# A change to a kernel

A Trainium2 kernel in Tile. Each change is traced through the code before it is run; then its result is given, and at the end why.

## The inputs

From the reference program:

~~~python
D_MODEL = 2048
BATCH = 1
SEQ = 512
DEPTH = 1
N_META = 16
CONV_W = D_MODEL // 2
N_CONV_GROUPS = 16
CONV_K = 3
RWKV_W = D_MODEL // 2
HEAD_N = 64
N_RWKV_HEADS = RWKV_W // HEAD_N
DECAY_LORA = 96
AAA_LORA = 96
GATE_LORA = 256
D_FF = 5632
FFN_K = 3
RMS_EPS = 1e-6
GN_EPS = 64e-5
DECAY_SCALE = math.exp(-0.5)
CONV_COLS = 3 * CONV_W
RWKV_COLS = 3 * RWKV_W + DECAY_LORA + AAA_LORA + GATE_LORA
IN_COLS = CONV_COLS + RWKV_COLS
kernel_name = "hymba_conv_rwkv7_hybrid_layer"
_drawn_inputs = setup_inputs
def setup_inputs(seed: int = 0) -> dict:
    key = jax.random.key(seed)
    ks = jax.random.split(key, 24)
    f32 = jnp.float32
    nrm = lambda k, shape, s: jax.random.normal(k, shape, f32) * s
    d = D_MODEL
    return {
        "x": nrm(ks[0], (BATCH, SEQ, d), 1.0),
        "meta_tokens": nrm(ks[1], (N_META, d), 1.0),
        "g_pre_mix": 1.0 + nrm(ks[2], (d,), 0.05),
        "w_in": nrm(ks[3], (d, IN_COLS), d ** -0.5),
        "conv_w": nrm(ks[4], (CONV_K, CONV_W), CONV_K ** -0.5),
        "mu_rwkv": jax.random.uniform(ks[5], (RWKV_COLS,), f32, 0.1, 0.9),
        "w_decay_up": nrm(ks[6], (DECAY_LORA, RWKV_W), 0.1 * DECAY_LORA ** -0.5),
        "w0": nrm(ks[7], (RWKV_W,), 0.5) - 0.5,
        "a_up": nrm(ks[8], (AAA_LORA, RWKV_W), 0.1 * AAA_LORA ** -0.5),
        "a0": nrm(ks[9], (RWKV_W,), 0.1),
        "g_up": nrm(ks[10], (GATE_LORA, RWKV_W), GATE_LORA ** -0.5),
        "k_k": 0.85 + nrm(ks[11], (RWKV_W,), 0.05),
        "k_a": 1.0 + nrm(ks[12], (RWKV_W,), 0.05),
        "r_k": nrm(ks[13], (N_RWKV_HEADS, HEAD_N), 0.1),
        "ln_x_w": 1.0 + nrm(ks[14], (RWKV_W,), 0.05),
        "ln_x_b": nrm(ks[15], (RWKV_W,), 0.02),
        "w_out": nrm(ks[16], (CONV_W + RWKV_W, d), (CONV_W + RWKV_W) ** -0.5),
        "g_post_mix": 1.0 + nrm(ks[17], (d,), 0.05),
        "g_pre_ffn": 1.0 + nrm(ks[18], (d,), 0.05),
        "w_gate_up": nrm(ks[19], (d, 2 * D_FF), d ** -0.5),
        "conv_ffn": nrm(ks[20], (FFN_K, D_FF), FFN_K ** -0.5),
        "w_down": nrm(ks[21], (D_FF, d), D_FF ** -0.5),
        "g_post_ffn": 1.0 + nrm(ks[22], (d,), 0.05),
    }
def setup_inputs(seed=0):
    import zlib
    import numpy as np
    out = dict(_drawn_inputs(seed))
    spreads = {}
    factors = {'w_decay_up': 8.0,
     'a_up': 3.415,
     'a0': 2.672,
     'k_k': 8.0,
     'ln_x_w': 3.116,
     'ln_x_b': 7.673}
    for name, (base, spread) in spreads.items():
        noise = np.random.default_rng([zlib.crc32(name.encode()), seed]).standard_normal(out[name].shape)
        drawn = base * np.exp(spread * noise) if base else spread * noise
        out[name] = __import__('jax').numpy.asarray(drawn.astype(out[name].dtype))
    for name, factor in factors.items():
        out[name] = (out[name] * factor).astype(out[name].dtype)
    return out
~~~

## The kernel

This version passes the check below. Parts that the changes do not touch are left out, as marked.

~~~python
import math
import concourse.bass as bass
import concourse.tile as tile
from concourse import mybir
F32 = mybir.dt.float32
F32R = mybir.dt.float32r
AF = mybir.ActivationFunctionType
ALU = mybir.AluOpType
AX = mybir.AxisListType
PSUM = bass.MemoryType.PSUM
DRAM = bass.MemoryType.DRAM
D = 2048
SEQ = 512
META = 16
L = SEQ + META
KT = D // 128
CW = 1024
NP = 8
C = 32
NC = 17
LP = NC * C
T0 = META - 2
TY = L - T0
FF = 5632
NF = FF // 128
GF = 4
NG = NF // GF
EPS = 1e-6
# ... lines 29 to 32 left out
for _n, _w in (("g_pre", KT), ("mu", 28), ("w0", NP), ("a0", NP), ("k_k", NP), ("k_a", NP), ("r_k", NP),
               ("lnw", NP), ("lnb", NP), ("conv_w", 3 * NP), ("g_post", KT), ("g_ffn", KT),
# ... lines 35 to 37 left out
T_WD, T_AD, T_GD, T_K, T_R, T_V, T_CC, T_CH, T_CB = 0, 1, 2, 4, 12, 20, 28, 36, 44
NT_IN = 52
KORD = (0, 1, 2, 3, 4, 5, 6, 8, 9, 10, 11, 12, 13, 14, 15, 7)
HP = 2000
HW = 258
HA = 264
D1, D2, D3, F3 = 1.8, 1.92, 2.05, 0.8
NS, NSE, NDE, ND, SD = 3.0, 3.42, 8.0, 8.15, 19.28
PD1, PD2, PD3 = 4.69, 14.27, 1.82
ID, LD, PO, FC = 37.04, 4.5, 7.0, 0.68
# ... lines 48 to 54 stand in the diff
    nc = tc.nc
    V, S, G, PE, SP = nc.vector, nc.scalar, nc.gpsimd, nc.tensor, nc.sync
    from contextlib import ExitStack
    ctx = ExitStack()
    cp = ctx.enter_context(tc.tile_pool(name="cp", bufs=1))
    ap = ctx.enter_context(tc.tile_pool(name="ap", bufs=1))
    wp = ctx.enter_context(tc.tile_pool(name="wp", bufs=2))
    mp = ctx.enter_context(tc.tile_pool(name="mp", bufs=2, space=PSUM))
    dp = ctx.enter_context(tc.tile_pool(name="dp", bufs=1, space=DRAM))
    par = cp.tile([128, NCOL], F32, name="par")
    SP.dma_start(par[:, :KT], I["par"][:, :KT])
# ... lines 66 to 68 left out
    S.activation(out=z0, in_=z0, func=AF.Copy, scale=1.0)
    omu = cp.tile([128, 28 + NP], F32, name="omu")
    def pc(n, i):
        return par[:, COLS[n] + i:COLS[n] + i + 1]
    if ysp is None:
        ysp = dp.tile([KT, 128, TY], F32, name="ysp")
    def wload(src, into=None):
        raw = wp.tile([128, 2 * HW], F32, name="raw", bufs=3)[:, :512]
        SP.dma_start(raw, src)
        hi, lo = into or (wp.tile([128, 512], F32R, name="whi", bufs=3), wp.tile([128, 512], F32R, name="wlo", bufs=3))
        S.copy(hi, raw)
        V.tensor_tensor(out=lo, in0=raw, in1=hi.bitcast(F32), op=ALU.subtract)
        return hi, lo
    def gemm(src, mov, spans, first=None, into=None, kept=None, parts=1):
        for ku in range(KT // 4):
            if kept is not None:
                hi, lo = kept[ku]
            else:
                hi, lo = wload(src[ku], into and into[ku]) if ku or first is None else first
            for k4 in range(4):
                k = ku * 4 + k4
                ws = slice(k4 * 128, k4 * 128 + 128)
                xh, xl = mov[k]
                for pi, (w, x) in enumerate(((hi, xh), (hi, xl), (lo, xh))):
                    for o, a, b in spans:
                        PE.matmul(o, w[:, ws], x[:, a:b], start=(k == 0 and pi == 0),
                                  stop=(k == KT - 1 and pi == 2))
                    if pi == 2 or parts == 3:
                        yield
    def run(g):
        for _ in g:
            pass
    def split(x, hi, lo, scale=None):
        if scale is None:
            S.copy(hi, x)
            V.tensor_tensor(out=lo, in0=x, in1=hi.bitcast(F32), op=ALU.subtract)
        else:
            S.activation(out=hi, in_=x, func=AF.Copy, scale=scale)
            V.scalar_tensor_tensor(out=lo, in0=x, scalar=scale, in1=hi.bitcast(F32), op0=ALU.mult, op1=ALU.subtract)
    def a_tiles(k, n):
        hi = ap.tile([128, L], F32R, name=f"ahi{k}")
        lo = ap.tile([128, L], F32R, name=f"alo{k}")
        return hi[:, :n], lo[:, :n]
    def rsqrt_guess(m, r, q):
        S.activation(out=r, in_=m, func=AF.Abs_reciprocal_sqrt)
        S.activation(out=q, in_=r, func=AF.Square)
        V.tensor_tensor(out=q, in0=m, in1=q, op=ALU.mult)
    def rms(ss, r, m, q, psp, tag, pb=2, eps=None):
        n = r.shape[-1]
        ps = psp.tile([128, 512], F32, name="psn", tag=tag, bufs=pb)[:, :n]
        for i, x in enumerate(ss):
            PE.matmul(ps, ones, x, start=(i == 0), stop=(i == len(ss) - 1))
        if eps is None:
            V.tensor_scalar(out=m, in0=ps, scalar1=1.0 / D, scalar2=EPS, op0=ALU.mult, op1=ALU.add)
        else:
            V.scalar_tensor_tensor(out=m, in0=ps, scalar=1.0 / D, in1=eps, op0=ALU.mult, op1=ALU.add)
        rsqrt_guess(m, r, q)
        V.tensor_scalar(out=q, in0=q, scalar1=-0.5, scalar2=1.5, op0=ALU.mult, op1=ALU.add)
        V.tensor_tensor(out=r, in0=r, in1=q, op=ALU.mult)
    HL = ((0, 264), (264, 528))
    HY = ((0, 258), (258, TY))
    with tc.tile_pool(name="p1", bufs=1) as p1, tc.tile_pool(name="aux", bufs=2, space=PSUM) as aux, \
            tc.tile_pool(name="st", bufs=2, space=PSUM) as stp, tc.manual_schedule(engines={mybir.EngineType.PE}):
# ... lines 132 to 143 left out
        ss = []
        for k in range(KT):
            xr = p1.tile([128, LP], F32, name="krv"[k % 3], bufs=2)[:, :L]
# ... lines 147 to 156 left out
            if k == 0:
                first = wload(I["w_in"][0][0])
            hi, lo = a_tiles(k, L)
            split(xr, hi, lo, pc("g_pre", k))
            xs.append((hi, lo))
            sq = p1.tile([128, LP], F32, name=("sg", "al", "t1", "t2", "t3", "Pi")[k if k < 2 else 2 + k % 4])[:, :L]
# ... lines 163 to 168 left out
        def inproj(t, halves, into=None):
            ps = mp.tile([128, 2, 512], F32, name="mps")
# ... lines 171 to 226 left out
                m, q = p1.tile([128, LP], F32, name="t1"), p1.tile([128, LP], F32, name="t2")
# ... lines 228 to 246 left out
        def lora(P, n):
# ... lines 248 to 250 left out
            raw, hi, lo = p1.tile([128, 256], F32, name="lr")[:, :m], w[:, :m], w[:, 512:512 + m]
# ... lines 252 to 254 left out
            for k in range(m // 128):
                x, ws = lox[n + k], slice(128 * k, 128 * k + 128)
                terms += [(hi[:, ws], x[0]), (hi[:, ws], x[1]), (lo[:, ws], x[0])]
            o = p1.tile([128, L], F32, name="lo")
# ... lines 259 to 275 left out
        def prep(P):
# ... lines 277 to 298 left out
            t1 = p1.tile([128, LP], F32, name="t1")
# ... lines 300 to 304 left out
            x = parts(t1, rtile("t3"), rtile("t2"))
            yield 0, PD1
            t2 = p1.tile([128, LP], F32, name="t2")
            for a, b, ps in blocksum(x):
                V.tensor_scalar(out=t2[:, a:b], in0=ps, scalar1=1e-24, scalar2=None, op0=ALU.max)
            t3 = p1.tile([128, LP], F32, name="t3")
# ... lines 311 to 325 left out
            br = p1.tile([128, LP], F32, name="t3")
            V.scalar_tensor_tensor(out=br[:, :L], in0=r[:, :L], scalar=pc("r_k", P), in1=k[:, :L], op0=ALU.mult, op1=ALU.mult)
            x = parts(br, rtile("t1"), rtile("t2"))
# ... lines 329 to 383 left out
        def inverse(s):
# ... lines 385 to 390 left out
            H = C // 2
            tb = p1.tile([128, 2 * C * C + C], F32, name="tb")[:NQ]
            bb, tt = tb[:, :C * C + C], tb[:, C * C:]
# ... lines 394 to 490 left out
        def head_norm(P, tags):
            def room(i, dtype=F32):
                return p1.tile([128, L if tags[i] == "lo" else LP], dtype, name=tags[i])
# ... lines 494 to 509 left out
            t1 = room(1)
# ... lines 511 to 513 left out
            t2 = room(2)
# ... lines 515 to 517 left out
            t3 = room(3)
# ... lines 519 to 522 left out
                bv = p1.tile([128, L], F32, name="lo")
# ... lines 524 to 526 left out
                g = p1.tile([128, L], F32, name="lo")
# ... lines 528 to 545 left out
            u = p1.tile([128, TY], F32, name="lo")
# ... lines 547 to 563 left out
        for P in range(NP):
# ... lines 565 to 570 left out
            if p:
# ... lines 572 to 576 left out
                else:
                    task(("last", 0), head_norm(P - 1, ("sg", "t1", "t2", "t3")), [("scan", s)], 2)
                    task(("last", 1), head_norm(P, ("al", "kk", "Pi", "lo")), [("scan", s)], 2)
# ... lines 580 to 586 left out
        held = None
        while tasks or any(fills) or cur:
# ... lines 589 to 591 left out
            go = [t for t in ready if t[4] <= now and (t[1][0] not in ("prep", "norm") or held in (None, t[1]))]
            if go:
                t = min(go, key=lambda t: t[0])
# ... lines 595 to 598 left out
                try:
                    with tc.high_priority(offset=0 if new and t[1][0] in ("ahead", "scan") else HP):
                        cost, delay = next(t[2])
# ... lines 602 to 613 left out
            if cur is None:
                for q in fills:
                    if q and all(a in done for a in q[0][2]):
                        cur = q.pop(0)
                        break
            if cur is None:
                now = max(now + 0.1, min(t[4] for t in ready))
                continue
            try:
                next(cur[1])
# ... lines 624 to 628 left out
        for i, k in enumerate(KORD):
            if k in ylast:
                yr = ylast[k]
            else:
                yr = p1.tile([128, LP], F32, name="rv"[i % 2], bufs=2)[:, :TY]
                SP.dma_start(yr, ysp[k])
            hi, lo = a_tiles(i, TY)
            split(yr, hi, lo)
            ys.append((hi, lo))
    with tc.tile_pool(name="p2", bufs=1) as p2, tc.tile_pool(name="ps2", bufs=1, space=PSUM) as ps2:
# ... lines 639 to 646 stand in the diff
            return p2.tile([128, 2 * HW], F32, name=name, bufs=1)
        def big(tag, dtype=F32R):
            return p2.tile([128, 1024], dtype, name=tag, bufs=WB[tag])
        def rms2(ss, r):
            n = r.shape[-1]
            m = small(n)
            rms(ss, r, m, small(n), ps2, "d")
            return m
        def by_half(t):
            return [t[:, i * HW:i * HW + b - a] for i, (a, b) in enumerate(HY)]
        ss, r1 = by_half(wide("hxh")), by_half(wide("hxl"))
        hs = [a_tiles(m, 2 * HA) for m in range(KT)]
        WIN = ((0, 258), (256, TY))
        sq = [None, None]
        def mixed(ps, m, i):
            a, b = HY[i]
            x = ps[i][:, :b - a]
            sq[i] = ss[i] if m == 0 else small(b - a)
            S.activation(out=sq[i], in_=x, func=AF.Square)
# ... lines 666 to 690 stand in the diff
            return [(ps[i][:, :b - a], a, b)]
        for m in range(KT - 3):
            t = mp.tile([128, 2, 512], F32, name="mps")
            ps = [t[:, i] for i in range(2)]
# ... lines 695 to 705 stand in the diff
                    t = mp.tile([128, 2, 512], F32, name="mps")
                    ps = [t[:, i] for i in range(2)]
                run(gemm(I["w_out"][m], ys, half(ps, 0), into=keep))
                mixed(ps, m, 0)
                last.append((ps, keep))
            n = 0
            res = iter(())
            for m, (ps, keep) in zip(range(KT - 3, KT), last):
                for _ in gemm(None, ys, half(ps, 1), kept=keep):
                    n += 1
# ... lines 716 to 726 stand in the diff
                raw = big("R", F32)
                SP.dma_start(raw, src)
                return raw
            def parted(raw, hi=None, lo=None):
                hi, lo = hi or [big("H")], lo or [big("O")]
                n = 1024 // len(hi)
                for i, x in enumerate(hi):
                    S.copy(x, raw[:, i * n:i * n + n])
                n = 1024 // len(lo)
                for i, x in enumerate(lo):
                    hn = len(hi) * n // 1024
                    hp = hi[0][:, i * n:i * n + n] if len(hi) == 1 else hi[i]
                    V.tensor_tensor(out=x, in0=raw[:, i * n:i * n + n], in1=hp.bitcast(F32), op=ALU.subtract)
                def at(parts, c):
                    n = 1024 // len(parts)
                    return parts[c // n][:, c % n:c % n + 128]
                return lambda c: at(hi, c), lambda c: at(lo, c)
            def standard(outs, w, m0, x, first, last):
                for j in range(KT // 2):
                    for pi, (p, q) in enumerate(((0, 0), (0, 1), (1, 0))):
                        for o, i, c in outs:
                            PE.matmul(o, w[p](128 * j), x(m0 + j, i)[q][:, c:258], start=(first and j == 0 and pi == 0),
# ... lines 749 to 808 stand in the diff
                z3 = zg.rearrange("p (i t) -> p i t", i=2)[:, i0:i1]
                r3 = rb.rearrange("p (i t) -> p i t", i=2)[:, i0:i1]
                w = slice(256 * i0, 256 * i1)
                def half3(x):
                    return x[:, w].rearrange("p (i t) -> p i t", t=256)
                def c0():
                    G.tensor_tensor(out=z3[:, :, :258], in0=z3[:, :, :258], in1=r3[:, :, :258], op=ALU.mult)
                def c1():
                    if "u" not in s:
                        s["u"] = wide()
                    S.activation(out=half3(s["u"]), in_=z3[:, :, 0:256], func=AF.Copy, scale=pc("conv_ffn", f))
                def c2():
                    u3 = half3(s["u"])
                    for i in (1, 2):
                        V.scalar_tensor_tensor(out=u3, in0=z3[:, :, i:i + 256], scalar=pc("conv_ffn", i * NF + f),
                                               in1=u3, op0=ALU.mult, op1=ALU.add)
                def c3():
                    u = s["u"]
                    S.activation(out=u[:, w], in_=u[:, w], func=AF.Silu)
                    if isinstance(up, list):
                        for i in range(2):
                            o = u[:, 256 * i:256 * i + 256]
                            V.tensor_tensor(out=o, in0=o, in1=up[i], op=ALU.mult)
                    else:
                        V.tensor_tensor(out=u[:, w], in0=u[:, w], in1=up[:, w], op=ALU.mult)
                def c4():
                    if f not in hid:
                        if f % GF < 3:
                            hid[f] = [wp.tile([128, 512], F32R, name=n, bufs=3) for n in ("whi", "wlo")]
                        else:
                            hid[f] = [p2.tile([128, 2 * HW], F32R, name=n, bufs=1)[:, :SEQ] for n in ("hxh", "hxl")]
                    split(s["u"][:, w], *[x[:, w] for x in hid[f]])
                return [c0, c1, c2, c3, c4]
            def plain(f, ps, pu):
# ... lines 843 to 892 stand in the diff
            def at(k, fn, *a):
                ev.setdefault(k, []).append(lambda: fn(*a))
            def seven(f):
                b = len(units)
# ... lines 897 to 935 stand in the diff
                    def pe():
# ... lines 937 to 960 stand in the diff
                        if i == 0:
# ... lines 962 to 982 stand in the diff
                    xs_ = hid[g * GF + i]
                    for pi, (p, q) in enumerate(((0, 0), (0, 1), (1, 0))):
                        PE.matmul(pd, w[p](512 * (m % 2) + 128 * i), xs_[q][:, a:b], start=(i == 0 and pi == 0),
                                  stop=(i == GF - 1 and pi == 2))
            def add_up(g, m, pd, a, b):
                if g == 0:
                    S.copy(acc[:, m, a:b], pd)
                else:
                    V.tensor_tensor(out=acc[:, m, a:b], in0=acc[:, m, a:b], in1=pd, op=ALU.add)
            def down(g, n):
                k = len(units)
                u = {}
                def get():
                    u["raw"] = load(I["w_down"][g, n])
                at(k - 5, get)
                def prep():
                    u["w"] = parted(u["raw"])
                def pe():
                    u["o"] = [ps2.tile([128, 512], F32, name="ud"[n % 2], bufs=2) for _ in range(2)]
                    for i in range(2):
                        down_pe(g, 2 * n + i, u["o"][i], u["w"], 0, SEQ, range(GF))
                def post():
                    for i in range(2):
                        add_up(g, 2 * n + i, u["o"][i], 0, SEQ)
                units.append((prep, pe, post))
            for f in range(3, NF):
                seven(f)
# ... lines 1010 to 1017 stand in the diff
                        units[k - 1][2]()
                    for e in ev.pop(k, []):
                        e()
                    if 0 <= k + 2 < len(units):
                        units[k + 2][0]()
            units[-1][2]()
            ev.pop("rest")()
            assert not ev, ev
            HS = SEQ // 2
            wd = []
            def last_w(n):
                if n == len(wd):
                    raw = load(I["w_down"][NG - 1, n])
                    if n < 2:
                        wd.append(parted(raw))
                    else:
                        two = [a_tiles(2 * n - 4 + i, SEQ) for i in range(2)]
                        wd.append(parted(raw, *zip(*two)))
                return wd[n]
            def last_down(a, b, after):
                def bank(m):
                    return ps2.tile([128, 512], F32, name="ud"[m % 2], bufs=2)[:, :b - a]
                early = {m: bank(m) for m in range(4 if a else 0)}
                for m in early:
                    down_pe(NG - 1, m, early[m], last_w(m // 2), a, b, range(GF - 1))
                for m in range(KT):
                    pd = early.get(m) or bank(m)
                    down_pe(NG - 1, m, pd, last_w(m // 2), a, b, range(GF - 1 if m in early else 0, GF))
# ... lines 1046 to 1052 stand in the diff
            def square(i):
                a, b = halves[i]
                def f(m):
                    if i == 0 and m == 2:
                        V.tensor_scalar(out=z0, in0=acc[:, 0, a:a + 1], scalar1=0.0, scalar2=1.0, op0=ALU.mult,
                                        op1=ALU.add)
                        S.activation(out=z0, in_=z0, func=AF.Abs_reciprocal_sqrt)
                    if m == 0:
                        sqs[i] = [ss3[i]]
                    x = ss3[i] if m == 0 else small(HS)
                    S.activation(out=x, in_=acc[:, m, a:b], func=AF.Square)
                    if 0 < m < KT - 1 - i:
                        G.tensor_tensor(out=ss3[i], in0=ss3[i], in1=x, op=ALU.add)
                    if m >= KT - 1 - i:
                        sqs[i].append(x)
                    S.activation(out=acc[:, m, a:b], in_=acc[:, m, a:b], func=AF.Copy, scale=pc("g_post_ffn", m))
                return f
            def finish(i, m, n):
                a, b = halves[i]
# ... lines 1072 to 1089 stand in the diff
                    second(m)
                    if m == N4:
                        rms3(0)
                    if N4 < m <= N4 + 8:
                        finish(0, 2 * (m - N4 - 1), 2)
                        if (m - N4) % 2 == 0:
                            store(0, 2 * (m - N4 - 2), 4)
                last_down(*halves[1], after)
                rms3(1)
                for m in range(0, KT, 2):
# ... lines 1100 to 1102 left out
def layout(np, inp):
# ... lines 1104 to 1106 left out
    r["xT"] = x.T.reshape(KT, 128, L)
# ... lines 1108 to 1120 left out
    r["w_gu"] = A["w_gate_up"].reshape(2, KT // 2, 128, 2, NF, 128).transpose(4, 3, 0, 2, 1, 5).reshape(NF, 4, 128, 1024)
    r["w_down"] = A["w_down"].reshape(NG, GF, 128, KT // 2, 2, 128).transpose(0, 3, 2, 4, 1, 5).reshape(
# ... lines 1123 to 1134 left out
    r["par"] = np.concatenate([col(v) for v in (
        A["g_pre_mix"], np.concatenate(mus), A["w0"], A["a0"], A["k_k"], A["k_a"], A["r_k"].reshape(-1), A["ln_x_w"],
# ... lines 1137 to 1149 left out
def kernel(**inputs):
# ... lines 1151 to 1155 left out
    I = {k: nc.dram_tensor(k + "_dram", v.shape, mybir.dt.from_np(v.dtype), kind="ExternalInput").ap()
# ... lines 1157 to 1163 left out
~~~

## The check

Each version is built for the chip and then run in the instruction-level simulator with its race detector on. The run must end, and the outputs must be finite and agree with the reference within bounds. A version can fail by a data race, a semaphore race, a deadlock, NaN or inf, wrong values, a read of memory that it has not written, or a refusal by the build. The simulator fills memory that was never written with NaN and refuses most reads of bytes that still belong to an earlier tile. Tile gives a tile its slot at its first write; tiles of one tag take their slots in the order in which the code first writes them, while other ready work may be reordered; a deadlock over slots is found when the kernel is built. The race detector takes semaphore waits and drains, with what follows from them, as order. Queue order serves between TensorE's matmuls and transposes, except in the row-tile case below; on another engine it does not order a compute instruction's write after an earlier compute instruction's read, whatever the distance. It also counts as data races, when nothing orders them, two engines on one PSUM bank and 32-partition quadrant, reads included; two matmuls from different row tiles of one tiling mode into one bank and quadrant; and two Pool instructions in which different Q7 cores both read or both write the same 16 partitions, the cores being counted from each operand's start partition. A wait on an engine's compute instruction covers its earlier compute instructions. Most reads of SBUF or PSUM bytes last written under another tensor's name are refused, padding included.

## Change 1, to the kernel above

~~~diff
--- before.py
+++ after.py
@@ -48,7 +48,7 @@
 LAG, LATE = 7, 6
 PARTS = 3
 N1, N2 = 9, 5
-N5 = 20
+J4 = 4
 N4 = 2
 GSUMS = ((0, 4, 8), (0, 2, 4, 8, 10))
 def hymba(tc, I, out, ysp=None):
@@ -639,8 +639,10 @@
         WB = {"R": 5, "H": 3, "O": 3}
         h = p2.tile([128, KT, TY], F32, name="acc", bufs=1)
         hsp = dp.tile([KT + 1, 128, SEQ], F32, name="hsp")
+        def two():
+            return p2.tile([128, 2, 258], F32, name="q", bufs=3)
         def small(n=258):
-            return p2.tile([128, 258], F32, name="q", bufs=6)[:, :n]
+            return two()[:, 0, :n]
         def wide(name="raw"):
             if name == "raw":
                 return wp.tile([128, 2 * HW], F32, name="raw", bufs=3)
@@ -666,25 +668,23 @@
             if 0 < m < KT - 1:
                 G.tensor_tensor(out=ss[i], in0=ss[i], in1=sq[i], op=ALU.add)
             S.activation(out=h[:, m, a:b], in_=x, func=AF.Copy, scale=pc("g_post", m))
-        def wait_t4(tt, m):
-            return tt[:, 2, m, 0], tt[:, 2, m, 1]
-        def residual(i, tt):
+        def residual(i, b12):
             a, b = HY[i]
             c, d = WIN[i]
-            for m in range(KT):
-                xr = small(b - a)
-                SP.dma_start(xr, I["xT"][m, :, T0 + a:T0 + b])
-                hm = small(b - a)
-                V.tensor_tensor(out=hm, in0=h[:, m, a:b], in1=r1[i], op=ALU.mult)
-                G.tensor_tensor(out=h[:, m, a:b], in0=hm, in1=xr, op=ALU.add)
-                hi, lo = act(tt, m, i)
-                split(h[:, m, c:d], hi, lo, pc("g_ffn", m))
+            for m in range(0, KT, 2):
+                xr = two()[:, :, :b - a]
+                SP.dma_start(xr, I["xT"][m:m + 2, :, T0 + a:T0 + b].rearrange("m p t -> p m t"))
+                x = h[:, m:m + 2, a:b]
+                V.tensor_tensor(out=x, in0=x, in1=r1[i].unsqueeze(1).to_broadcast([128, 2, b - a]), op=ALU.mult)
+                G.tensor_tensor(out=x, in0=x, in1=xr, op=ALU.add)
+                for n in (m, m + 1):
+                    split(h[:, n, c:d], *act(b12, n, i), pc("g_ffn", n))
                 if i:
-                    SP.dma_start(hsp[m], h[:, m, 2:])
+                    SP.dma_start(hsp[m:m + 2].rearrange("m p t -> p m t"), h[:, m:m + 2, 2:])
                 yield
-        def act(tt, m, i):
+        def act(b12, m, i):
             if i and m < KT // 2:
-                return [x[:, :258] for x in wait_t4(tt, m)]
+                return [b12[:, m, p] for p in range(2)]
             return [x[:, i * HA:i * HA + 258] for x in hs[m]]
         def half(ps, i):
             a, b = HY[i]
@@ -695,11 +695,11 @@
             run(gemm(I["w_out"][m], ys, [half(ps, i)[0] for i in range(2)]))
             for i in range(2):
                 mixed(ps, m, i)
-        kw = p2.tile([128, 3, 4, 2, 512], F32R, name="tt", bufs=1)
         with tc.manual_schedule(engines={mybir.EngineType.PE}):
             last = []
             for n, m in enumerate(range(KT - 3, KT)):
-                keep = [(kw[:, n, ku, 0], kw[:, n, ku, 1]) for ku in range(KT // 4)]
+                kw = p2.tile([128, KT // 4, 2, 512], F32R, name=f"tt{n}", bufs=1)
+                keep = [(kw[:, ku, 0], kw[:, ku, 1]) for ku in range(KT // 4)]
                 if n == 0:
                     ps = [ps2.tile([128, 512], F32, name="u", bufs=2) for _ in range(2)]
                 else:
@@ -716,11 +716,14 @@
                     if n == N1:
                         rms2([ss[0], sq[0]], r1[0])
                         res = residual(0, None)
-                    if n % 2 == 0:
+                    if n % 4 == 0:
                         next(res, None)
                 mixed(ps, m, 1)
             run(res)
-            tt = p2.tile([128, 3, KT // 2, 2, 258], F32R, name="tt", bufs=1)
+            H = KT // 2
+            def block(n):
+                return p2.tile([128, H, 2, 258], F32R, name=f"tt{n}", bufs=1)
+            b12 = block(2)
             rb = wide("rb")
             rw = [rb[:, i * HW:i * HW + 258] for i in range(2)]
             def load(src):
@@ -749,60 +752,7 @@
                                       stop=(last and j == KT // 2 - 1 and pi == 2))
                     yield
             def x_of(m, i):
-                return act(tt, m, i)
-            t = mp.tile([128, 2, 512], F32, name="mps")
-            u0 = ps2.tile([128, 512], F32, name="u", bufs=2)
-            f0 = [t[:, i, :258] for i in range(2)], [u0[:, i * 256:i * 256 + 256] for i in range(2)]
-            ws = []
-            for b in range(4):
-                raw = load(I["w_gu"][0, b])
-                two = lambda n: [wp.tile([128, 512], F32R, name=n, bufs=3) for _ in range(2)]
-                hi = None if b < 2 else [big("R")] if b == 2 else two("whi")
-                lo = None if b < 3 else two("wlo")
-                ws.append(parted(raw, hi, lo))
-            res = iter(())
-            n = 0
-            for i in range(2):
-                for b in range(4):
-                    o = (f0[b // 2][i], i, 2 * (b // 2))
-                    for _ in standard([o], ws[b], KT // 2 * (b % 2), x_of, b % 2 == 0, b % 2 == 1):
-                        if i == 0 and n == N2:
-                            rms2([ss[1], sq[1]], r1[1])
-                            res = residual(1, tt)
-                        n += 1
-                        next(res, None)
-                run(res)
-            H = KT // 2
-            def sums():
-                for j in range(H):
-                    g0, g1 = pc("g_ffn", j), pc("g_ffn", H + j)
-                    w = [slice(c, d) for c, d in WIN]
-                    b11 = small(258)
-                    S.activation(out=b11, in_=h[:, j, w[0]], func=AF.Copy, scale=g0)
-                    t1 = small(258)
-                    V.scalar_tensor_tensor(out=t1, in0=h[:, j, w[1]], scalar=g0, in1=b11, op0=ALU.mult,
-                                           op1=ALU.subtract)
-                    split(t1, *[x[:, HA:HA + 258] for x in hs[j]])
-                    yield
-                    t2 = small(258)
-                    V.scalar_tensor_tensor(out=t2, in0=h[:, H + j, w[1]], scalar=g1, in1=t1, op0=ALU.mult,
-                                           op1=ALU.subtract)
-                    split(t2, *[tt[:, 0, j, p, :258] for p in range(2)])
-                    yield
-                    t3 = small(258)
-                    G.tensor_tensor(out=t3, in0=t2, in1=b11, op=ALU.subtract)
-                    split(t3, *[tt[:, 1, j, p, :258] for p in range(2)])
-                    yield
-            def last_sum():
-                for j in range(H):
-                    t2 = small(258)
-                    V.tensor_tensor(out=t2, in0=tt[:, 0, j, 0, :258].bitcast(F32), in1=tt[:, 0, j, 1, :258].bitcast(F32),
-                                    op=ALU.add)
-                    t4 = small(258)
-                    V.scalar_tensor_tensor(out=t4, in0=h[:, H + j, 0:258], scalar=pc("g_ffn", H + j), in1=t2,
-                                           op0=ALU.mult, op1=ALU.subtract)
-                    split(t4, *[tt[:, 2, j, p, :258] for p in range(2)])
-                    yield
+                return act(b12, m, i)
             hid = {}
             def chain(f, zg, up, i0=0, i1=2, s=None):
                 s = {} if s is None else s
@@ -843,50 +793,110 @@
                 zg = wide()
                 for i in range(2):
                     S.copy(zg[:, i * HW:i * HW + 258], ps[i])
-                for c in chain(f, zg, pu):
-                    c()
-            sb = [wide() for _ in range(2)]
+                return chain(f, zg, pu)
+            def first(f, n):
+                t = mp.tile([128, 2, 512], F32, name="mps")
+                u = ps2.tile([128, 512], F32, name="u", bufs=2)
+                return [t[:, i, :258] for i in range(2)], [u[:, i * 256:i * 256 + 256] for i in range(2)]
+            def halves2(ff, w, i):
+                for b in range(4):
+                    o = (ff[b // 2][i], i, 2 * (b // 2))
+                    yield from standard([o], w[b], H * (b % 2), x_of, b % 2 == 0, b % 2 == 1)
+            ff = [first(0, 0), first(1, 1)]
+            w0, w1 = [], []
+            for b in range(4):
+                def pair(n):
+                    return [wp.tile([128, 512], F32R, name=n, bufs=3) for _ in range(2)]
+                w0.append(parted(load(I["w_gu"][0, b]), None if b < 3 else pair("whi"), None if b < 3 else pair("wlo")))
+            for b in range(4):
+                if b % 2 == 0:
+                    t = p2.tile([128, 2, 2, 1024], F32R, name=f"tt{b // 2}", bufs=1)
+                w1.append(parted(load(I["w_gu"][1, b]), [t[:, b % 2, 0]], [t[:, b % 2, 1]]))
+            def beside():
+                yield from residual(1, b12)
+                sb = [wide() for _ in range(2)]
+                for j in range(H):
+                    for n in (2 * j, 2 * j + 1):
+                        x = sb[j % 2] if n < 4 and n % 2 == 0 else two().rearrange("p a b -> p (a b)")
+                        S.activation(out=x[:, :TY], in_=h[:, n], func=AF.Square)
+                        if x is not sb[j % 2]:
+                            (G, V)[j % 2].tensor_tensor(out=sb[j % 2][:, :TY], in0=sb[j % 2][:, :TY], in1=x[:, :TY],
+                                                        op=ALU.add)
+                    yield
+                    x = two()
+                    S.activation(out=x[:, 0], in_=h[:, j, 0:258], func=AF.Copy, scale=pc("g_ffn", j))
+                    V.scalar_tensor_tensor(out=x[:, 1], in0=h[:, j, 256:TY], scalar=pc("g_ffn", j), in1=x[:, 0],
+                                           op0=ALU.mult, op1=ALU.subtract)
+                    split(x[:, 1], *[y[:, HA:HA + 258] for y in hs[j]])
+                    yield
+                norms.append(sb)
+            def sums(X2, X3):
+                for j in range(0, H, 2):
+                    t, u = two(), two()
+                    for i in range(2):
+                        V.tensor_tensor(out=t[:, i], in0=hs[j + i][0][:, HA:HA + 258].bitcast(F32),
+                                        in1=hs[j + i][1][:, HA:HA + 258].bitcast(F32), op=ALU.add)
+                        V.scalar_tensor_tensor(out=t[:, i], in0=h[:, H + j + i, 256:TY], scalar=pc("g_ffn", H + j + i),
+                                               in1=t[:, i], op0=ALU.mult, op1=ALU.subtract)
+                        S.activation(out=u[:, i], in_=h[:, j + i, 0:258], func=AF.Copy, scale=pc("g_ffn", j + i))
+                    split(t, X2[:, j:j + 2, 0], X2[:, j:j + 2, 1])
+                    yield
+                    G.tensor_tensor(out=u, in0=t, in1=u, op=ALU.subtract)
+                    split(u, X3[:, j:j + 2, 0], X3[:, j:j + 2, 1])
+                    yield
+            def last_sum(X2, X4, j, n):
+                t = two()[:, :n]
+                V.tensor_tensor(out=t, in0=X2[:, j:j + n, 0].bitcast(F32), in1=X2[:, j:j + n, 1].bitcast(F32), op=ALU.add)
+                for i in range(n):
+                    V.scalar_tensor_tensor(out=t[:, i], in0=h[:, H + j + i, 0:258], scalar=pc("g_ffn", H + j + i),
+                                           in1=t[:, i], op0=ALU.mult, op1=ALU.subtract)
+                split(t, X4[:, j:j + n, 0], X4[:, j:j + n, 1])
+            norms = []
+            res = iter(())
+            side = iter(())
             n = 0
-            su = sums()
-            pend = [(0, f0)]
-            for f in (1, 2):
-                t = mp.tile([128, 2, 512], F32, name="mps")
-                ff = [t[:, i, :258] for i in range(2)], [ps2.tile([128, 512], F32, name=n_, bufs=2)[:, :256] for n_ in "ud"]
-                for b in (0, 2, 1, 3):
-                    w = parted(load(I["w_gu"][f, b]))
-                    outs = [(ff[b // 2][i], i, 2 * (b // 2)) for i in range(2)]
-                    if f == 2 and b == 1:
-                        run(su)
-                        su = last_sum()
-                    for _ in standard(outs, w, KT // 2 * (b % 2), x_of, b % 2 == 0, b % 2 == 1):
-                        if n < KT:
-                            for i, (c, d) in enumerate(HY):
-                                acc_, e = sb[n % 2], (G, V)[n % 2]
-                                x = acc_[:, c:d] if n < 2 else small(d - c)
-                                S.activation(out=x, in_=h[:, n, c:d], func=AF.Square)
-                                if n > 1:
-                                    e.tensor_tensor(out=acc_[:, c:d], in0=acc_[:, c:d], in1=x, op=ALU.add)
-                        if n == N5:
-                            for i, (c, d) in enumerate(HY):
-                                m2 = rms2([x[:, c:d] for x in sb], rb[:, i * HW + 2 * i:i * HW + 2 * i + d - c])
-                                SP.dma_start(hsp[KT, :, 256 * i:256 * i + 256], m2[:, 2 - 2 * i:])
-                            V.tensor_copy(rb[:, HW:HW + 2], rb[:, 256:258])
-                            for p in pend:
-                                plain(p[0], *p[1])
-                            pend = []
+            for i in range(2):
+                for f in ((0, 1), (1, 0))[i]:
+                    for _ in halves2(ff[f], (w0, w1)[f], i):
                         n += 1
+                        if n == N2:
+                            rms2([ss[1], sq[1]], r1[1])
+                            res = beside()
+                        if n % 2 == 0:
+                            next(res, None)
+            run(res)
+            sb, = norms
+            for i, (c, d) in enumerate(HY):
+                m2 = rms2([x[:, c:d] for x in sb], rb[:, i * HW + 2 * i:i * HW + 2 * i + d - c])
+                SP.dma_start(hsp[KT, :, 256 * i:256 * i + 256], m2[:, 2 - 2 * i:])
+            V.tensor_copy(rb[:, HW:HW + 2], rb[:, 256:258])
+            chains = [plain(f, *ff[f]) for f in range(2)]
+            t = mp.tile([128, 2, 512], F32, name="mps")
+            f2 = [t[:, i, :258] for i in range(2)], [ps2.tile([128, 512], F32, name="d", bufs=2)[:, :256] for _ in range(2)]
+            T2, T3 = block(0), block(1)
+            su = sums(T2, T3)
+            n = 0
+            for b in (0, 2, 1, 3):
+                w = parted(load(I["w_gu"][2, b]))
+                outs = [(f2[b // 2][i], i, 2 * (b // 2)) for i in range(2)]
+                for _ in standard(outs, w, H * (b % 2), x_of, b % 2 == 0, b % 2 == 1):
+                    n += 1
+                    if n % 3 == 0:
+                        if n % 2 and any(chains):
+                            (chains[0] or chains[1]).pop(0)()
                         next(su, None)
-                pend.append((f, ff))
-                if n > N5:
-                    for p in pend:
-                        plain(p[0], *p[1])
-                    pend = []
+            for c in chains:
+                for x in c:
+                    x()
             run(su)
+            T4 = block(2)
+            for j in range(0, J4, 2):
+                last_sum(T2, T4, j, 2)
             X11 = [[x[:, :258] for x in hs[j]] for j in range(H)]
             X21 = [[x[:, :258] for x in hs[H + j]] for j in range(H)]
             X22 = [[x[:, HA:HA + 258] for x in hs[H + j]] for j in range(H)]
             X1 = [[x[:, HA:HA + 258] for x in hs[j]] for j in range(H)]
-            X2, X3, X4 = ([[tt[:, n, j, p, :258] for p in range(2)] for j in range(H)] for n in range(3))
+            X2, X3, X4 = ([[t[:, j, p] for p in range(2)] for j in range(H)] for t in (T2, T3, T4))
             acc = p2.tile([128, KT, SEQ], F32, name="acc", bufs=1)
             units = []
             ev = {}
@@ -897,39 +907,37 @@
                 s = {}
                 def get(n, i):
                     s[n] = load(I["w_gu"][f, i])
-                def total(e, o, a, c, op):
-                    if o not in s:
-                        s[o] = big("R", F32)
-                    e.tensor_tensor(out=s[o], in0=s[a], in1=s[c], op=op)
-                def plus(o, a, c, e=V):
-                    e.tensor_tensor(out=o, in0=a, in1=c, op=ALU.add)
-                at(b - 5, get, "a22", 3)
+                def total(e, o, x, y, op):
+                    e.tensor_tensor(out=s[o], in0=s[x], in1=s[y], op=op)
+                def s1():
+                    s["s1"] = big("R", F32)
+                    total(V, "s1", "a21", "a22", ALU.add)
+                def plus(o, x, y):
+                    V.tensor_tensor(out=o, in0=x, in1=y, op=ALU.add)
+                at(b - 6, get, "a22", 3)
                 at(b - 5, get, "a21", 2)
                 at(b - 4, get, "a11", 0)
+                at(b - 2, s1)
                 at(b - 2, get, "a12", 1)
-                at(b - 2, total, V, "s1", "a21", "a22", ALU.add)
-                at(b, lambda: V.tensor_tensor(out=s["a22"], in0=s["s1"], in1=s["a11"], op=ALU.subtract))
-                at(b + 1, lambda: G.tensor_tensor(out=s["a11"], in0=s["a11"], in1=s["a21"], op=ALU.subtract))
-                at(b + 1, lambda: V.tensor_tensor(out=s["s1"], in0=s["a12"], in1=s["a22"], op=ALU.subtract))
+                at(b - 1, total, V, "a11", "s1", "a11", ALU.subtract)
+                at(b, total, G, "a21", "a22", "a11", ALU.subtract)
+                at(b, total, V, "s1", "a12", "a11", ALU.subtract)
                 def kept(n):
                     def post(o):
                         s[n] = small()
                         S.copy(s[n], o)
                     return post
-                def p6(o):
-                    u2 = small()
-                    plus(u2, o, s["m1"])
-                    plus(s["m5"], s["m5"], u2, G)
-                    plus(s["m4"], s["m4"], u2, G)
                 def p3(o):
-                    s["zg"], s["zu"] = wide(), wide()
-                    plus(s["zg"][:, HW:HW + 258], o, s["m5"])
+                    s["zg"] = wide()
+                    plus(s["zg"][:, HW:HW + 258], o, s["u2"])
                 def p7(o):
-                    for i, m in ((1, "m5"), (0, "m4")):
-                        plus(s["zu"][:, 256 * i:256 * i + 256], o[:, 2:], s[m][:, 2:])
+                    s["zu"] = wide()
+                    plus(s["zu"][:, 256:512], o[:, 2:], s["m5"][:, 2:])
                 def p2_(o):
                     plus(s["zg"][:, :258], o, s["m1"])
-                def unit(raw, x, bank, post):
+                def p4(o):
+                    S.copy(s["zu"][:, :256], o[:, 2:])
+                def unit(raw, x, bank, post, go=False):
                     u = {}
                     def prep():
                         u["w"] = parted(s[raw])
@@ -937,24 +945,25 @@
                         if bank is None:
                             o = ps2.tile([128, 512], F32, name="u", bufs=2)[:, :258]
                         else:
-                            if bank == 0:
+                            if "mps" not in s:
                                 s["mps"] = mp.tile([128, 2, 512], F32, name="mps")
                             o = s["mps"][:, bank, :258]
                         hi, lo = u["w"]
                         for j in range(H):
                             for q in range(2):
-                                PE.matmul(o, hi(128 * j), x[j][q], start=(j == 0 and q == 0), stop=False)
+                                PE.matmul(o, hi(128 * j), x[j][q], start=(j == 0 and q == 0 and not go), stop=False,
+                                          skip_group_check=True)
                         for j in range(H):
-                            PE.matmul(o, lo(128 * j), x[j][0], start=False, stop=j == H - 1)
+                            PE.matmul(o, lo(128 * j), x[j][0], start=False, stop=j == H - 1, skip_group_check=True)
                         u["o"] = o
                     units.append((prep, pe, lambda: post(u["o"])))
-                unit("a22", X4, None, kept("m4"))
                 unit("a11", X11, 0, kept("m1"))
                 unit("s1", X1, 1, kept("m5"))
-                unit("a22", X2, None, p6)
-                unit("s1", X22, 0, p3)
-                unit("a11", X3, 1, p7)
+                unit("a11", X2, 0, kept("u2"), True)
+                unit("s1", X22, 1, p3, True)
+                unit("a21", X3, 0, p7, True)
                 unit("a12", X21, None, p2_)
+                unit("a22", X4, 0, p4, True)
                 e = len(units)
                 if f < NF - 1:
                     def step(i):
@@ -962,21 +971,20 @@
                             s["chain"] = chain(f, s["zg"], s["zu"])
                         s["chain"][i]()
                     for i in range(5):
-                        at(e + (i if i < 4 or f % GF else 8), step, i)
+                        at(e - 1 + (i if i < 4 or f % GF else 9), step, i)
                 else:
-                    s["two"] = {}
+                    two = {}
                     def begin(i):
-                        s["c", i] = chain(f, s["zg"], s["zu"], i, i + 1, s["two"])
+                        s["c", i] = chain(f, s["zg"], s["zu"], i, i + 1, two)
                         s["c", i][0]()
-                    at(b + 5, begin, 1)
-                    at(b + 6, lambda: s["c", 1][1]())
-                    at(b + 6, lambda: s["c", 1][2]())
                     def rest():
-                        for i in (3, 4):
-                            s["c", 1][i]()
-                        begin(0)
                         for i in range(1, 5):
                             s["c", 0][i]()
+                    at(b + 5, begin, 1)
+                    at(b + 5, lambda: s["c", 1][1]())
+                    at(b + 6, begin, 0)
+                    for i in (2, 3, 4):
+                        at(b + 6, lambda i=i: s["c", 1][i]())
                     ev["rest"] = rest
             def down_pe(g, m, pd, w, a, b, ii):
                 for i in ii:
@@ -1010,8 +1018,13 @@
                 if f % GF == 0:
                     for n in range(KT // 2):
                         down(f // GF - 1, n)
+            c2 = []
+            for i, k in enumerate((0, 0, 1, 2, 3, 4)):
+                at(k, lambda i=i: (c2.extend(plain(2, *f2)) if not i else c2.pop(0)()))
+            for i, j in enumerate(range(J4, H)):
+                at(1 + i, last_sum, T2, T4, j, 1)
             with tc.manual_schedule(engines={mybir.EngineType.DVE, mybir.EngineType.Activation, mybir.EngineType.Pool}):
-                for k in range(-5, len(units)):
+                for k in range(-6, len(units)):
                     if k >= 0:
                         units[k][1]()
                     if k > 0:
@@ -1046,7 +1059,8 @@
                     add_up(NG - 1, m, pd, a, b)
                     after(m)
             halves = (HS, SEQ), (0, HS)
-            hl = p2.tile([128, KT + 1, SEQ], F32, name="tt", bufs=1)
+            hh = [p2.tile([128, H, SEQ], F32, name=f"tt{n}", bufs=1) for n in range(2)]
+            m2 = p2.tile([128, SEQ], F32, name="tt2", bufs=1)
             s3_, r3_ = wide(), wide()
             ss3, r3 = ([t[:, i * HW:i * HW + HS] for i in range(2)] for t in (s3_, r3_))
             sqs = [None, None]
@@ -1072,18 +1086,18 @@
                 o = acc[:, m:m + n, a:b]
                 V.tensor_tensor(out=o, in0=o, in1=r3[i].unsqueeze(1).to_broadcast([128, n, HS]), op=ALU.mult)
                 e = G if m in GSUMS[i] else V
-                e.tensor_tensor(out=o, in0=o, in1=hl[:, m:m + n, a:b], op=ALU.add)
+                e.tensor_tensor(out=o, in0=o, in1=hh[m // H][:, m % H:m % H + n, a:b], op=ALU.add)
             def store(i, m, n):
                 a, b = halves[i]
                 SP.dma_start(out[m:m + n, :, a:b].rearrange("m p t -> p m t"), acc[:, m:m + n, a:b])
             def rms3(i):
                 n = HS
-                rms(sqs[i], r3[i], small(n), small(n), ps2, "u", eps=hl[:, KT, halves[i][0]:halves[i][1]])
+                rms(sqs[i], r3[i], small(n), small(n), ps2, "u", eps=m2[:, slice(*halves[i])])
             last_down(*halves[0], square(0))
             for m in range(0, KT, 4):
-                SP.dma_start(hl[:, m:m + 4], hsp[m:m + 4].rearrange("m p t -> p m t"))
-            SP.dma_start(hl[:, KT], hsp[KT])
-            S.activation(out=hl[:, KT], in_=hl[:, KT], func=AF.Copy, scale=EPS)
+                SP.dma_start(hh[m // H][:, m % H:m % H + 4], hsp[m:m + 4].rearrange("m p t -> p m t"))
+            SP.dma_start(m2, hsp[KT])
+            S.activation(out=m2, in_=m2, func=AF.Copy, scale=EPS)
             with tc.manual_schedule(engines={mybir.EngineType.DVE}):
                 second = square(1)
                 def after(m):
~~~

### Trace

1. The diff, in its order.
   - N5 is dropped and J4 = 4 is added.
   - `small` becomes `two()[:, 0, :n]`. Tag "q" goes from 6 tiles of [128, 258] to 3 of [128, 2, 258].
   - `residual` works on pairs of m, in place in `h`, with DMAs over two rows of `hsp`.
   - Tag "tt" splits into "tt0", "tt1" and "tt2".
   - The f = 0 and f = 1 products run together (`halves2`, banks of "mps" and "u"). `beside` is new, and `sums` and `last_sum` are rewritten.
   - `seven` has a new weight-sum order, partial sums kept in PSUM (`go`), a new unit order and new event indices.
   - f = 2's chain and the second half of `last_sum` move to events 0 to 4.
   - The loop starts at -6. `hl` becomes `hh` plus `m2`.

2. Space. "q" was 6 x 1032 = 6192 bytes before padding and is now 3 x 2064 = 6192 before padding. "tt" was 3*8*2*258*4 = 49536, and three blocks of 16512 make the same total. `kw` (16384), the w1 tiles (16384) and `hh` (8*512*4 = 16384) all fit under 16512. PSUM is 2 x 2 banks of "mps", 2 of "u" and 2 of "d", so 8. Closed.

3. `residual`. For i = 0, x is `h[:, m:m+2, 0:258]`, `r1[0]` is 258 wide and xr is `[:, :, :258]`. For i = 1 all are 256 wide. Window (256, 514) takes columns 256 and 257 from residual(0), which `run(res)` has finished. The steps fall at n = 12, 16, ..., 40, so 8 steps are done before n = 48. The Pool add has SBUF operands only. `hsp[m:m+2]` receives columns 2 to 513, already final. Holds.

4. Are the i = 1 operands written before they are read? `rms2` runs at n = 5, and the residual steps take n = 6, 8, ..., 20. The first i = 1 matmul follows n = 64. `b12` and the HA halves of hs[8..15] are written by then. `beside` writes T1 only into the HA halves of hs[0..7], which `act` does not read for i = 1. Its 24 yields end well before n = 128, so `norms` is filled. Closed by those counts.

5. PSUM of `first`. The two up halves share one "u" bank, columns 0:256 and 256:512. The i = 0 group is complete before the i = 1 group's start flag, which by the Trainium skill's PSUM page clears bits and not data. Gate halves lie in separate banks. Holds.

6. Algebra of `seven`. s1 = a21+a22; a11 becomes S2 = s1-a11; a21 becomes a22-S2 = a11-a21; s1 becomes a12-S2. Bank 0 accumulates M1, then M1+M6 (u2), then +M7, then +M4, with X4 = X21-T2, which gives up window 0. Bank 1 holds M5, then M5+M3, and adding u2 gives gate window 1. `p7` adds m5, and `p2_` adds m1 to M2. All four outputs are right. Only M1 and M5 carry a start flag, and the next groups add where the bits are set, as the PSUM page says.

7. Weight order around b. Unit b's prep runs at loop b-2 and reads the old a11; S2 is made at b-1; unit b+1's prep reads s1 at b-1; s1 is overwritten at b; unit b+2's prep reads S2 at b. a22 stays whole until its prep at b+4. Events begin at b-6 = -6, the loop's first trip. Five "R" tiles are live at most, and a later a22 load waits at worst for the prep at b+4, which needs nothing later. Closed.

8. Reads between PE groups. post(b) is emitted at loop b+1 and the PE work of b+2 into bank 0 at loop b+2. post(b+2) at b+3 precedes the PE work of b+4, and post(b+4) at b+5 precedes that of b+6. Closed.

9. "raw" tiles, 3 slots: zg is first written at loop b+4, zu at b+5, u at b+7. Their last reads fall at b+8, b+9 and b+10, before zg' at b+11. The f%4 == 0 case ends at b+15, with zg' at b+19. Holds.

10. "q" tiles inside the manually scheduled loop. Each `small()` takes one whole "q" slot of three. For f = 3, b = 0, `kept` runs as a post:
    - loop 1: units[0] post, m1 written; last read by `p2_`, units[5] post, loop 6.
    - loop 2: units[1] post, m5 written; last read by `p7`, units[4] post, loop 5.
    - loop 3: units[2] post, u2 written; last read by `p3`, units[3] post, loop 4.

    In steady state that is three live tiles in three slots, which fits with nothing to spare.

11. Does anything else take a "q" slot in those trips? `for i, j in enumerate(range(J4, H)): at(1 + i, last_sum, T2, T4, j, 1)` places `last_sum` at k = 1, 2, 3, 4, and each call begins with `t = two()[:, :n]`. Loop 1: m1 and t, 2 slots. Loop 2: m1, m5 and t, 3 slots; that t is released after its split. Loop 3: the post comes first (`units[k - 1][2]()`), so m1, m5 and u2 are live; then event 3 runs `last_sum` for j = 6, whose t needs a fourth slot.

12. Could one of the three be freed first? All three releases hang on `plus`, a `V.tensor_tensor`, in loops 4, 5 and 6. The first write of t is also `V.tensor_tensor(out=t, ...)`, in loop 3. The loop stands under `tc.manual_schedule` with DVE, Activation and Pool, so the Vector order is the code's: t's write precedes `p3`. t waits for a slot that only a later instruction of the same queue releases. u2 cannot be placed after t either, since tiles of one tag are first written in code order. The cycle closes.

13. Is the same pressure met earlier? `rms2` at n = 9 holds sq[0], m and q: 3 slots. At n = 5 it holds sq[1], m and q: 3. `sums` holds t and u. These fit.

14. Weighing. Addresses, algebra, PSUM flags and the other tags hold where printed. The slot cycle on "q" at loop 3 does not depend on timing and would be found when the kernel is built, before any value is computed. Expected: a deadlock over slots, with `last_sum` for j = 6 waiting on m1, m5 and u2.

Verdict before the run: it deadlocks (chance of passing: 5 in 100).

### Result

The version deadlocked.

~~~text
DeadlockException: Deadlock detected!
Tile tt0_27041 (needed by I-27405, InstDMACopy from kernel.py::1098) is waiting for a slot of tag 'tt0' (without tag= or offset=, a tile's tag is its name) of pool 'p2' (bufs=1); all of that tag's slots are held by tt0_14373.
Tile tt1_27042 (needed by I-27407, InstDMACopy from kernel.py::1098) is waiting for a slot of tag 'tt1' (without tag= or offset=, a tile's tag is its name) of pool 'p2' (bufs=1); all of that tag's slots are held by tt1_14374.
Tile tt2_27043 (needed by I-27409, InstDMACopy from kernel.py::1099) is waiting for a slot of tag 'tt2' (without tag= or offset=, a tile's tag is its name) of pool 'p2' (bufs=1); all of that tag's slots are held by tt2_14667.
Tile q_14846 (needed by I-14847, InstTensorTensor from kernel.py::849) is waiting for a slot of tag 'q' (without tag= or offset=, a tile's tag is its name) of pool 'p2' (bufs=3); all of that tag's slots are held by q_14761, q_14800, q_14839.
If the tiles on a line above must be live at the same time, raise bufs= for their tag or give some of them another tag.
  line 1173, in kernel: with tile.TileContext(nc, schedule_with_timeline_sim=True) as tc:
~~~

## Trying a fix

Steps 10 to 12 found it. The last Tile line of the message is tag 'q' (bufs=3): q_14846, for the InstTensorTensor I-14847 at kernel.py::849, waits on q_14761, q_14800 and q_14839, which fit `m1`, `m5` and `u2`. The tt0, tt1 and tt2 lines are tail tiles queued behind.

~~~diff
--- before.py
+++ after.py
@@ -1022,6 +1022,6 @@
             for i, k in enumerate((0, 0, 1, 2, 3, 4)):
                 at(k, lambda i=i: (c2.extend(plain(2, *f2)) if not i else c2.pop(0)()))
-            for i, j in enumerate(range(J4, H)):
-                at(1 + i, last_sum, T2, T4, j, 1)
+            for k, j in zip((1, 2, 4, 5), range(J4, H)):
+                at(k, last_sum, T2, T4, j, 1)
             with tc.manual_schedule(engines={mybir.EngineType.DVE, mybir.EngineType.Activation, mybir.EngineType.Pool}):
                 for k in range(-6, len(units)):
~~~

Trip 3 keeps its three "q" tiles alone. In trip 4 `p3` reads `u2` before the event's t; in trip 5 `p7` has released `m5` as well, so t always finds a slot. X4 is complete after trip 5, before units[6] reads it in trip 6, and `h` is still whole. The "R" and "raw" counts also close on a recount. What remains is a fault in the rewritten products or tail that the build's deadlock hid. Chance of passing: 77 in 100.

The patched version passed the check.

The run confirms that the build finishes and the check passes; the patched version was not run on a chip. The patch cures the fault: only j = 6 and j = 7 move, to trips 4 and 5, and nothing is undone. It gives up lead time, since j = 7 now ends one trip before the `X4` unit's matmuls. By the same count trips 0, 1, 2 and 4 should serve too, since no "q" tile of `seven` is live in trip 0; that placement was not run.

## Why change 1 failed

The rule that decides the case comes from the message and the code: a tile's first write waits for a slot, and an engine under `tc.manual_schedule` cannot reach a release that stands later in its own queue. Before the change the second half of `last_sum` ran as `su`, finished by `run(su)` ahead of that loop, so its tiles never met the partial products that `kept` holds.

On a chip. The build stops while the instructions are being ordered, so no program exists and nothing reaches a chip.

The trace in hindsight. Steps 10 to 12 decided it, and they hold; the message confirms the tag, the three holders and the kind of the waiting instruction.

Step 6 is false in "Only M1 and M5 carry a start flag": M2, the `unit("a12", X21, None, p2_)` call, has `go=False` and starts too, so three do.

Step 13 is false in "holds sq[0], m and q: 3 slots". The matmuls in `rms` read sq[0] before m is first written, so of these three at most two need be live. The same holds for sq[1] at n = 5.

The build stop left the failing version's algebra and PSUM sums unrun. The patched version keeps those lines unchanged and passed, which bears them out for the check.

To carry over. When a helper that takes a tile of a shared tag is moved into a loop whose engine order is fixed, count the live tiles of that tag trip by trip, posts and events in code order. Where all slots are taken, check that the release of one of them does not stand behind the new tile's first write, either on that engine or through work that waits for it.
